# A change to a kernel

A Trainium2 kernel in Tile for eight cores. Each change is traced through the code before it is run; then its result is given, and at the end why.

## The inputs

From the reference program:

~~~python
D_MODEL = 1024
BATCH = 1
SEQ = 256
DEPTH = 2
CTX_LEN = 256
GRID_W = 64
ROPE_BASE = 10000.0
EPS = 1e-6
DA_HEADS = 4
DA_DIM = 64
DA_VDIM = 2 * DA_DIM
Q_BLOCK = 128
SW_HEADS = 8
SW_KV_HEADS = 2
SW_GROUP = SW_HEADS // SW_KV_HEADS
SW_DIM = 64
WINDOW = 128
RT_HEADS = 4
RT_KDIM = 64
RT_VDIM = 128
RT_CHUNK = 128
BRANCH_W = 512
N_BRANCH = 3
SPLIT_SIZES = (
    DA_HEADS * 2 * DA_DIM, DA_HEADS * 2 * DA_DIM, DA_HEADS * DA_VDIM,
    SW_HEADS * SW_DIM, SW_KV_HEADS * SW_DIM, SW_KV_HEADS * SW_DIM,
    RT_HEADS * RT_KDIM, RT_HEADS * RT_KDIM, RT_HEADS * RT_VDIM,
    RT_HEADS * RT_VDIM,
    N_BRANCH * D_MODEL,
)
D_IN = sum(SPLIT_SIZES)
N_EXPERTS = 16
N_GROUPS = 4
EXPERTS_PER_GROUP = N_EXPERTS // N_GROUPS
TOP_K = 2
D_EXPERT = 512
kernel_name = "hybrid_diffusion_trunk_diffattn_swa_retnet_groupmoe"
_drawn_inputs = setup_float32
def setup_float32(seed: int = 0) -> dict:
    key = jax.random.key(0)
    ks = jax.random.split(key, 24)
    nrm = lambda k, shape, s: jax.random.normal(k, shape, jnp.float32) * s
    L, D, E, F = DEPTH, D_MODEL, N_EXPERTS, D_EXPERT
    gamma_logit = jnp.log(2.0 ** (5.0 + jnp.arange(RT_HEADS, dtype=jnp.float32)) - 1.0)
    return {
        "x": nrm(ks[0], (BATCH, SEQ, D), 1.0),
        "c": nrm(ks[1], (BATCH, D), 1.0),
        "ctx": nrm(ks[2], (BATCH, CTX_LEN, D), 1.0),
        "c_ctx": nrm(ks[3], (D,), 1.0),
        "w_ada": nrm(ks[4], (L, D, 6 * D), 0.5 * D ** -0.5),
        "b_ada": nrm(ks[5], (L, 6 * D), 0.01),
        "norm_mix_g": 1.0 + nrm(ks[6], (L, D), 0.05),
        "norm_ffn_g": 1.0 + nrm(ks[7], (L, D), 0.05),
        "w_in": nrm(ks[8], (L, D, D_IN), D ** -0.5),
        "diff_lambda": nrm(ks[9], (L, 4, DA_DIM), 0.1),
        "diff_subln_g": 1.0 + nrm(ks[10], (L, DA_VDIM), 0.05),
        "swa_sink": nrm(ks[11], (L, SW_HEADS), 0.5),
        "ret_decay": gamma_logit + nrm(ks[12], (L, 2, RT_HEADS), 0.1),
        "ret_gn_g": 1.0 + nrm(ks[13], (L, RT_HEADS * RT_VDIM), 0.05),
        "w_branch": nrm(ks[14], (L, N_BRANCH, BRANCH_W, D), BRANCH_W ** -0.5),
        "w_out": nrm(ks[15], (L, D, D), D ** -0.5),
        "router_w": nrm(ks[16], (D, E), D ** -0.5),
        "router_b": nrm(ks[17], (E,), 0.01),
        "w_exp_gate": nrm(ks[18], (L, E, D, F), D ** -0.5),
        "w_exp_up": nrm(ks[19], (L, E, D, F), D ** -0.5),
        "w_exp_down": nrm(ks[20], (L, E, F, D), F ** -0.5),
        "final_g": 1.0 + nrm(ks[21], (D,), 0.05),
    }
def setup_float32(seed=0):
    import zlib
    import numpy as np
    out = dict(_drawn_inputs(seed))
    spreads = {}
    factors = {'swa_sink': 8.0}
    for name, (base, spread) in spreads.items():
        noise = np.random.default_rng([zlib.crc32(name.encode()), seed]).standard_normal(out[name].shape)
        drawn = base * np.exp(spread * noise) if base else spread * noise
        out[name] = jnp.asarray(drawn.astype(out[name].dtype))
    for name, factor in factors.items():
        out[name] = (out[name] * factor).astype(out[name].dtype)
    return out
def setup_inputs():
    return {k: jnp.asarray(v).astype(jnp.bfloat16) for k, v in setup_float32(0).items()}
~~~

## The kernel

This version passes the check below. Parts that the changes do not touch are left out, as marked.

~~~python
import math
import numpy as np
import ml_dtypes
from concourse import mybir, bass
BF = mybir.dt.bfloat16
F32 = mybir.dt.float32
ALU = mybir.AluOpType
AF = mybir.ActivationFunctionType
AX = mybir.AxisListType
G8 = [list(range(8))]
ALLC = ("core_a", "core_b", "hbm")
NBF = ml_dtypes.bfloat16
def input_shard_spec():
    return {
        "w_exp_gate": (None, ALLC, None, None),
        "w_exp_up": (None, ALLC, None, None),
        "w_exp_down": (None, ALLC, None, None),
        "w_out": (None, ALLC, None),
    }
def host_tables():
    t = {}
    eye = np.eye(128, dtype=np.float32)
# ... lines 23 to 29 left out
    slot = np.tile(np.arange(128, dtype=np.float32), (128, 1))
# ... lines 31 to 33 left out
    cols = np.tile(np.arange(64, dtype=np.float32), 4)
    ang = np.concatenate([rows[:, None] * inv, cols[:, None] * inv], axis=-1).astype(np.float32)
    cos = np.tile(np.cos(ang).T, (4, 1)).astype(np.float32)
    sin = np.tile(np.sin(ang).T, (4, 1)).astype(np.float32)
# ... lines 38 to 41 left out
    gp = np.tile(np.array([4, 3, 2, 1], np.float32), (128, 1))
# ... lines 43 to 78 left out
def kernel(tc, ins, outs):
    nc = tc.nc
    V, S, P, T, D = nc.vector, nc.scalar, nc.gpsimd, nc.tensor, nc.sync
    tabs = {k: nc.inline_tensor(np.ascontiguousarray(v), name="tb_" + k) for k, v in host_tables().items()}
    from contextlib import ExitStack
    with ExitStack() as es:
        es.enter_context(tc.manual_schedule(engines={mybir.EngineType.SP}))
        cp = es.enter_context(tc.sbuf_pool(name="cp", bufs=1))
        wp = es.enter_context(tc.sbuf_pool(name="wp", bufs=1))
        ap = es.enter_context(tc.sbuf_pool(name="ap", bufs=1))
        pp = es.enter_context(tc.psum_pool(name="pp", bufs=1))
        dp = es.enter_context(tc.tile_pool(name="dram", bufs=1, space=bass.MemoryType.DRAM))
        def big(shape, dt=F32):
            return pp.tile(shape, dt, name="big", tag="big", bufs=4)
        def trp(shape, dt=BF):
            return pp.tile(shape, dt, name="trp", tag="trp", bufs=2)
        def sm(shape):
            return pp.tile(shape, F32, name="sm", tag="sm", bufs=2)
# ... lines 97 to 101 left out
        def evac(out, in_, eng=None):
            _ev[0] ^= 1
            if eng == "v" or (eng is None and _ev[0]):
                V.tensor_copy(out, in_)
            else:
                S.activation(out, in_, AF.Copy)
# ... lines 108 to 111 left out
        DEP = mybir.DependencyInfo(mybir.DependencyClass.Sync, mybir.DependencyReason.DATA)
        ORD = mybir.DependencyInfo(mybir.DependencyClass.NoSync, mybir.DependencyReason.DATA)
        chain = []
        st8 = {}
        gate_ = [None, 0]
        def after(i, j):
            tc.add_manual_dep(i.ins, j.ins.name, ORD, reason="issue order")
        pfd = [6]
        def pf(out, in_):
            i = D.dma_start(out=out, in_=in_)
            if len(chain) >= pfd[0]:
                tc.add_manual_dep(i.ins, chain[-pfd[0]].ins.name, DEP, reason="bounded prefetch depth")
            if gate_[0] is not None:
                tc.add_manual_dep(i.ins, gate_[0].ins.name, DEP, reason="prefetch window")
                gate_[1] -= 1
                if gate_[1] == 0:
                    gate_[0] = None
            chain.append(i)
        def window(inst, depth):
            pfd[0] = depth
            gate_[0], gate_[1] = inst, depth
        def rsqrt(out, in_, n, eps, scale=1.0):
            x = ap.tile([128, 64], F32, name="nx", tag="nx", bufs=2)[:, 0:n]
            xh = ap.tile([128, 64], F32, name="nh", tag="nh", bufs=2)[:, 0:n]
            w = ap.tile([128, 64], F32, name="nw", tag="nw", bufs=2)[:, 0:n]
# ... lines 137 to 145 left out
        svA = cp.tile([32, 128], BF, name="svA")
        S.dma_start(out=svA[0:8, :], in_=ins["c"][0].rearrange("(k p) -> k p", p=128))
        S.dma_start(out=svA[8:16, :], in_=ins["c_ctx"][:].rearrange("(k p) -> k p", p=128))
        sp = cp.tile([128, 8], F32, name="sp")
        cb = cp.tile([128, 512], BF, name="cb")
        S.dma_start(out=cb[:], in_=tabs["cb"][:])
        s128 = sp[:, 4:5]
        ident, rot, tri, slot = cb[:, 0:128], cb[:, 128:256], cb[:, 256:384], cb[:, 384:512]
        def load_adaA(l):
            w = wp.tile([128, 8, 256], BF, name="wadaA", tag="wadaA", bufs=1)
            src = ins["w_ada"][l].rearrange("(k p) c -> p k c", p=128)[:, :, bass.ds(pid * 256, 256)]
            for k in range(0, 8, 4):
                pf(w[:, k:k + 4], src[:, k:k + 4])
            return w
        def load_adaB(l):
            w = wp.tile([128, 8, 512], BF, name="wadaB", tag="wadaB", bufs=1)
            src = ins["w_ada"][l].rearrange("(k p) c -> p k c", p=128)[:, :, bass.ds(pid * 512 + 2048, 512)]
            for k in range(0, 8, 2):
                pf(w[:, k:k + 2], src[:, k:k + 2])
            return w
# ... lines 166 to 168 left out
        xr = ap.tile([64, 1024], BF, name="xr", tag="h1")
        for z in range(2):
            D.dma_start(out=xr[32 * z:32 * z + 32, :], in_=ins["x" if z == 0 else "ctx"][0][bass.ds(pid * 32, 32), :])
        rdk = cp.tile([128, 4, 4], BF, name="rdk")
        D.dma_start(out=rdk[:], in_=ins["ret_decay"][:].rearrange("l f h -> (l f h)").unsqueeze(0).broadcast_to([128, 16]).rearrange("p (a h) -> p a h", h=4))
        D.dma_start(out=sp[:], in_=tabs["pf"][bass.ds(pid * 128, 128), :])
        es = ap.tile([64, 1152], BF, name="es", tag="vs")
        fgr = cp.tile([4, 256], BF, name="fgr")
        dl = ap.tile([128, 2, 4, 64], BF, name="dl", tag="cgs")
        snk = cp.tile([128, 2, 8], BF, name="snk")
        hgn = cp.tile([128, 2, 2, 128], BF, name="hgn")
        rwb = cp.tile([128, 8, 16], BF, name="rwb")
        rb = cp.tile([128, 16], BF, name="rb")
        def small_loads():
            D.dma_start(out=es[:], in_=tabs["es"][:])
            D.dma_start(out=fgr[:], in_=ins["final_g"][:].rearrange("(r f) -> r f", r=4))
            D.dma_start(out=dl[:].rearrange("p l a b -> p (l a b)"),
                        in_=ins["diff_lambda"][:].rearrange("l a b -> (l a b)").unsqueeze(0).broadcast_to([128, 512]))
            D.dma_start(out=snk[:].rearrange("p l h -> p (l h)"), in_=ins["swa_sink"][:].rearrange("l h -> (l h)").unsqueeze(0).broadcast_to([128, 16]))
            D.dma_start(out=hgn[:, 0].rearrange("p l f -> p (l f)"), in_=ins["diff_subln_g"][:].rearrange("l f -> (l f)").unsqueeze(0).broadcast_to([128, 256]))
            for l in range(2):
                D.dma_start(out=hgn[:, 1, l, :], in_=ins["ret_gn_g"][l:l + 1, bass.ds(hq * 128, 128)].broadcast_to([128, 128]))
            D.dma_start(out=rwb[:], in_=ins["router_w"][:].rearrange("(k p) e -> p k e", p=128))
            D.dma_start(out=rb[:], in_=ins["router_b"][:].unsqueeze(0).broadcast_to([128, 16]))
        sv = cp.tile([128, 128], BF, name="sv")
        V.memset(sv[:], 0.0)
        def load_win(l):
            src = ins["w_in"][l].rearrange("(k p) c -> p k c", p=128)
            wk = wp.tile([128, 8, 256], BF, name="wk", tag="wk", bufs=1)
            wq = wp.tile([128, 8, 320], BF, name="wq", tag="wq", bufs=1)
            wv = wp.tile([128, 8, 320], BF, name="wv", tag="wv", bufs=1)
            wc = wp.tile([128, 8, 128], BF, name="wc", tag="wc", bufs=1)
            wg = wp.tile([128, 8, 384], BF, name="wg", tag="wg", bufs=1)
            def ld(dst, off, n):
                h = 4 if n > 64 else 8
                for k in range(0, 8, h):
                    pf(dst[:, k:k + h], src[:, k:k + h, bass.ds(off, n)])
            ld(wk[:, :, 0:128], hq * 128 + 512, 128)
            ld(wk[:, :, 128:192], kvq * 64 + 2048, 64)
            ld(wk[:, :, 192:256], hq * 64 + 2560, 64)
            if l == 0:
                small_loads()
                D.dma_start(out=cr[:], in_=tabs["cr"][:])
                pfd[0] = 3
            ld(wq[:, :, 0:128], hq * 128, 128)
            ld(wq[:, :, 128:192], hq * 128 + 1536, 64)
            ld(wq[:, :, 192:256], hq * 64 + 2304, 64)
            ld(wq[:, :, 256:320], hq * 128 + 1600, 64)
            ld(wv[:, :, 0:128], hq * 128 + 1024, 128)
            ld(wv[:, :, 128:192], kvq * 64 + 2176, 64)
            ld(wv[:, :, 192:320], hq * 128 + 2816, 128)
            def rest():
                ld(wc[:], hq * 128 + 3328, 128)
                for b in range(3):
                    ld(wg[:, :, b * 128:(b + 1) * 128], pid * 128 + (3840 + b * 1024), 128)
            if l == 0:
                rope_tabs()
                st8["rest"] = rest
            else:
                rest()
            return wk, wq, wv, wc, wg
        def load_mid(l):
            wb = wp.tile([128, 3, 4, 128], BF, name="wb", tag="wb", bufs=1)
            wo = wp.tile([128, 1024], BF, name="wo", tag="wo", bufs=1)
            for b in range(3):
                pf(out=wb[:, b], in_=ins["w_branch"][l, b].rearrange("(k p) c -> p k c", p=128)[:, :, bass.ds(pid * 128, 128)])
            pf(out=wo[:], in_=ins["w_out"][l])
            return wb, wo
        def ld_exp(shape, src):
            t = wp.tile(shape, BF, name="we", tag="we", bufs=6)
            step = shape[1] // 4
            for k in range(0, shape[1], step):
                pf(t[:, k:k + step], src[:, k:k + step])
            return t
        def load_gu(l):
            r = []
            for e in range(2):
                a = ld_exp([128, 8, 512], ins["w_exp_gate"][l, e].rearrange("(k p) c -> p k c", p=128))
                b = ld_exp([128, 8, 512], ins["w_exp_up"][l, e].rearrange("(k p) c -> p k c", p=128))
                r.append((a, b))
            return r
        def load_dn(l):
            for e in range(2):
                ew[l][e] += (ld_exp([128, 4, 1024], ins["w_exp_down"][l, e].rearrange("(k p) c -> p k c", p=128)),)
        def vecs():
            for l in range(2):
                D.dma_start(out=sv[6 * l:6 * l + 2, :], in_=ins["b_ada"][l, bass.ds(pid * 256, 256)].rearrange("(i p) -> i p", p=128))
                D.dma_start(out=sv[6 * l + 2:6 * l + 6, :], in_=ins["b_ada"][l, bass.ds(pid * 512 + 2048, 512)].rearrange("(i p) -> i p", p=128))
                D.dma_start(out=sv[12 + 6 * l:14 + 6 * l, :], in_=ins["norm_mix_g"][l, bass.ds((pid % 4) * 256, 256)].rearrange("(i p) -> i p", p=128))
                D.dma_start(out=sv[14 + 6 * l:18 + 6 * l, :], in_=ins["norm_ffn_g"][l, bass.ds((pid % 2) * 512, 512)].rearrange("(i p) -> i p", p=128))
        cr = cp.tile([128, 512], F32, name="cr")
        cs = cr[:].rearrange("p (a b) -> p a b", a=2)
        sf = cp.tile([128, 256], F32, name="sf")
        csq = sf[:, 0:256].rearrange("p (a b) -> p a b", a=2)
        wmask = cp.tile([128, 256], BF, name="wmask")
        def rope_tabs():
            D.dma_start(out=sf[:], in_=tabs["sf"][bass.ds(sq * 128, 128), :])
            D.dma_start(out=wmask[:], in_=tabs["sb"][bass.ds(sq * 128, 128), :])
        win = [load_win(0), None]
        mid = [None, None]
        cf = cp.tile([128, 584], F32, name="cf")
        def loads2():
            st8["wB0"] = load_adaB(0)
            vecs()
            D.dma_start(out=cf[:], in_=tabs["cf"][:])
            st8["rest"]()
            mid[0] = load_mid(0)
            ew[0] = load_gu(0)
        ew = [None, None]
# ... lines 278 to 280 left out
        ones = cp.tile([128, 128], BF, name="ones")
# ... lines 282 to 284 left out
        svtA = cp.tile([128, 20], F32, name="svtA")
        V.tensor_copy(svtA[:], svpA[:, 0:20])
        tcd = cp.tile([128, 16], F32, name="tcd")
        S.activation(tcd[:], svtA[:, 0:16], AF.Tanh, scale=0.5)
        tc2 = cp.tile([128, 16], F32, name="tc2")
        P.tensor_scalar(tc2[:], tcd[:], 1.0, 0.5, ALU.add, ALU.mult)
        cnd = cp.tile([128, 16], F32, name="cnd")
        P.tensor_tensor(cnd[:], tc2[:], svtA[:, 0:16], ALU.mult)
        cond = cp.tile([128, 2, 2, 8], BF, name="cond")
        P.tensor_copy(cond[:, 0].rearrange("p a b -> p (a b)"), cnd[:])
        P.tensor_tensor(cond[:, 1].rearrange("p a b -> p (a b)"), cnd[:], cond[:, 0].rearrange("p a b -> p (a b)"), ALU.subtract)
        wd = [cp.tile([128, 4, 128], F32, name=f"wd{l}") for l in range(2)]
        dt = ap.tile([128, 2, 128], F32, name="dt", tag="snd0")
        P.iota(dt[:], [[-128, 2], [1, 128]], base=0, channel_multiplier=-1, allow_small_or_imprecise_dtypes=True)
        P.tensor_scalar(dt[:], dt[:], s128, None, ALU.add)
        dm = ap.tile([128, 2, 2, 128], BF, name="dm", tag="ho1")
        nd = ap.tile([128, 2, 2, 128], F32, name="nd", tag="snd1")
# ... lines 302 to 304 left out
        def decay_logs():
            rz = cp.tile([128, 4], F32, name="rz")
            V.tensor_copy(rz[:], rdk[:, :, bass.ds(vh, 1)].rearrange("p a h -> p (a h)"))
            ra = cp.tile([128, 4], F32, name="ra")
            S.activation(ra[:], rz[:], AF.Abs)
            S.activation(ra[:], ra[:], AF.Exp, scale=-1.0)
            y = cp.tile([128, 4], F32, name="ly")
            u = cp.tile([128, 4], F32, name="lu")
            V.tensor_scalar_add(u[:], ra[:], 1.0)
            V.tensor_scalar_mul(y[:], ra[:], 0.7)
            for it in range(2):
                ey = cp.tile([128, 4], F32, name=f"ey{it}")
                S.activation(ey[:], y[:], AF.Exp)
                n_, d_ = cp.tile([128, 4], F32, name=f"hn{it}"), cp.tile([128, 4], F32, name=f"hd{it}")
# ... lines 319 to 326 left out
        lg = cp.tile([128, 4], F32, name="lg")
        lg256 = cp.tile([128, 4], F32, name="lg256")
        nlg = cp.tile([128, 4], F32, name="nlg")
        decay_logs()
        def decay_consts():
            for l in range(2):
                t0 = ap.tile([128, 4, 128], F32, name="t0", tag="mt", bufs=2)
                t1 = ap.tile([128, 4, 128], F32, name="t1", tag="mu", bufs=1)
                f0, f1 = slice(2 * l, 2 * l + 1), slice(2 * l + 1, 2 * l + 2)
                S.activation(t0[:, 0:2], nd[:, 0], AF.Exp, scale=lg[:, f0])
                S.activation(t1[:, 0:2], nd[:, 1], AF.Exp, scale=lg[:, f1])
                S.activation(t0[:, 2:4], dt[:], AF.Exp, scale=lg[:, f0], bias=lg256[:, f0])
                S.activation(t1[:, 2:4], dt[:], AF.Exp, scale=nlg[:, f1], bias=lg256[:, f1])
                pool_(t0[:, 0:2], t0[:, 0:2], dm[:, 0], ALU.mult)
                P.tensor_tensor(t1[:, 0:2], t1[:, 0:2], dm[:, 1], ALU.mult)
                P.tensor_tensor(wd[l][:], t0[:], t1[:], ALU.add)
        modA = [cp.tile([128, 2, 8, 2], F32, name=f"modA{l}") for l in range(2)]
        modB = [cp.tile([128, 4, 8, 2], F32, name=f"modB{l}") for l in range(2)]
        dA1 = dp.tile([2, 2048], F32, name="dA1")
        dB = [dp.tile([2, 4096], F32, name=f"dB{l}") for l in range(2)]
        def exchange(dst, src, pat, kw, sizes=None):
            with tc.collective(replica_groups=G8, shared_outs=[dst], sems=1) as cc:
                i = cc.remote_dma_broadcast_einops(dst, src, remote_sem=cc.sems[0], sizes=sizes, **{kw: pat})
                w = cc.wait_inc(cc.sems[0], i, acquire=[dst])
            return w
        def exchange2(ds, ss, pat, kw, sizes=None):
            with tc.collective(replica_groups=G8, shared_outs=ds, sems=len(ds)) as cc:
                for n, (dst, src) in enumerate(zip(ds, ss)):
                    i = cc.remote_dma_broadcast_einops(dst, src, remote_sem=cc.sems[n], sizes=sizes, **{kw: pat})
                    w = cc.wait_inc(cc.sems[n], i, acquire=[dst])
            return w
        def ada_mm(w, nblk, first=None):
            pa = sm([128, nblk, 2, 2])
            for i in range(nblk):
                for k in range(8):
                    mm = T.matmul(pa[:, i], w[:, k, i * 128:(i + 1) * 128], cond[:, :, :, k], start=(k == 0), stop=(k == 7))
                    if first is not None:
                        after(mm, first)
            return pa
        def ada_fin(l, pa, nblk, bias, gain, iscol, dstt, dram, nm):
            bt = ap.tile([128, 2, nblk], F32, name=nm + "b", tag=nm + "b")
            V.tensor_scalar(bt[:, 0], bias, sp[:, iscol:iscol + 1], None, ALU.add)
            V.tensor_scalar(bt[:, 1], gain, sp[:, iscol:iscol + 1], sp[:, iscol + 1:iscol + 2], ALU.mult, ALU.add)
            mo = ap.tile([128, nblk, 2], F32, name=nm, tag=nm)
# ... lines 371 to 375 left out
            if dram is not None:
# ... lines 377 to 379 left out
                rows = ap.tile([4, 2, 128], F32, name="adar", tag="cgt")
# ... lines 381 to 388 left out
        natB = [None, None]
        def load_nat(l):
            nb = 2 - l
            n = wp.tile([128, nb, 4, 256], F32, name="natB", tag="natB", bufs=1)
            src = dB[l][0:nb, :].rearrange("z (m r f) -> r z m f", m=4, r=4)
            for a in range(2):
                for r in range(4):
                    D.dma_start(out=n[a * 64 + r * 16:a * 64 + r * 16 + 16].rearrange("p z m f -> p (z m) f"),
                                in_=src[r].rearrange("z m f -> (z m) f").unsqueeze(0).broadcast_to([16, 4 * nb, 256]))
            natB[l] = n
        def load_natA():
            n = wp.tile([128, 2, 2, 256], F32, name="natA", tag="natA", bufs=1)
            src = dA1[:].rearrange("z (m r f) -> r z m f", m=2, r=4)
            for a in range(2):
                for r in range(4):
                    D.dma_start(out=n[a * 64 + r * 16:a * 64 + r * 16 + 16].rearrange("p z m f -> p (z m) f"),
                                in_=src[r].rearrange("z m f -> (z m) f").unsqueeze(0).broadcast_to([16, 4, 256]))
            return n
        anchor = {}
        def gather_hT(hTs):
            h = [ap.tile([128, 8, 256], BF, name=f"h{z}", tag=f"h{z}") for z in range(2)]
            anchor["h1"] = exchange2([x[:].rearrange("p k (r i) -> p k r i", r=8) for x in h], hTs, "R p k i -> S p k R i", "repeat")
            return h
# ... lines 412 to 416 left out
        x2 = ap.tile([128, 8, 64], BF, name="x2", tag="cgt")
# ... lines 418 to 421 left out
        r0 = ap.tile([128, 64], F32, name="r0", tag="r0")
        rsqrt(r0[:], pn0[:], 64, 1e-6, 1.0 / 1024)
        xt = ap.tile([128, 8, 64], F32, name="xt", tag="mu")
        V.tensor_tensor(xt[:], xpt[:], r0[:].unsqueeze(1).broadcast_to([128, 8, 64]), ALU.mult)
        xo = cp.tile([128, 2, 256], F32, name="xo")
# ... lines 427 to 431 left out
        fg = cp.tile([128, 256], BF, name="fg")
# ... lines 433 to 435 left out
        rw = cp.tile([128, 8, 16], F32, name="rw")
# ... lines 437 to 439 left out
        for z in range(2):
            xz = xt[:, :, 32 * z:32 * z + 32]
            V.tensor_tensor(xz, xz, modA[0][:, 1, :, z:z + 1].broadcast_to([128, 8, 32]), ALU.mult)
            hT = ap.tile([128, 8, 32], BF, name="hT", tag="hT", bufs=2)
            hlast[0] = V.tensor_tensor(hT[:], xz, modA[0][:, 0, :, z:z + 1].broadcast_to([128, 8, 32]), ALU.add)
            hx.append(hT[:])
        hx = gather_hT(hx)
        svt = cp.tile([128, 24], F32, name="svt")
        lam = cp.tile([128, 2], F32, name="lam")
        nlam = cp.tile([128, 2], F32, name="nlam")
        gsub = cp.tile([128, 2, 128], F32, name="gsub")
        nsk = cp.tile([128, 2, 2], F32, name="nsk")
        skf = cp.tile([128, 2, 2], F32, name="skf")
        def pool_(*a):
            after(P.tensor_tensor(*a), anchor["h1"])
        def small_consts():
            lt1 = ap.tile([128, 2, 2, 64], F32, name="lt1", tag="mt", bufs=2)
            pool_(lt1[:], dl[:, :, 0:4:2, :], dl[:, :, 1:4:2, :], ALU.mult)
            ls = cp.tile([128, 4], F32, name="ls")
            V.tensor_reduce(ls[:].rearrange("p (a b) -> p a b", a=2), lt1[:], AX.X, ALU.add)
            le = cp.tile([128, 2, 2], F32, name="le")
            S.activation(le[:].rearrange("p a b -> p (a b)"), ls[:], AF.Exp)
            P.tensor_tensor(lam[:], le[:, :, 0], le[:, :, 1], ALU.subtract)
            lam_init = [0.8 - 0.6 * math.exp(-0.3 * l) for l in range(2)]
            for l in range(2):
                P.tensor_scalar(lam[:, l:l + 1], lam[:, l:l + 1], lam_init[l], 0.0, ALU.add, ALU.add)
                P.tensor_scalar(gsub[:, l, :], hgn[:, 0, l, :], 1.0 - lam_init[l], 0.0, ALU.mult, ALU.add)
            P.tensor_scalar(nlam[:], lam[:], -1.0, 0.0, ALU.mult, ALU.add)
            P.tensor_copy(skf[:], snk[:, :, bass.ds(ph2, 2)])
            P.tensor_scalar(nsk[:], skf[:], -1.0, 0.0, ALU.mult, ALU.add)
        rwz = [None, None]
        csb = [None, None]
        def router_consts(l):
            nb = 2 - l
            w = cp.tile([128, 2, 8, 16], F32, name=f"rwz{l}")
            pl = sm([64, 16])
            for z in range(nb):
                V.tensor_tensor(w[:, z], rw[:], modB[l][:, 2, :, z:z + 1].broadcast_to([128, 8, 16]), ALU.mult)
                for j in range(8):
                    T.matmul(pl[32 * z:32 * z + 32, :], modB[l][:, 1, j, z:z + 1].broadcast_to([128, 32]), rw[:, j, :], start=(j == 0), stop=(j == 7))
            c = cp.tile([64, 16], F32, name=f"csb{l}")
            V.tensor_copy(c[0:32 * nb], pl[0:32 * nb])
            rwz[l], csb[l] = w, c
        def mixers(l, hx, hooks):
            nb = 2 - l
            wk, wq, wv, wc, wg = win[l]
            ho = [ap.tile([128, 8, 128], BF, name=f"ho{z}", tag=f"ho{z}") for z in range(nb)]
            for z in range(nb):
                hoi = V.tensor_copy(ho[z][:], hx[z][:, :, bass.ds(vsq * 128, 128)])
            if l == 1:
                window(hoi, 5)
                mid[1] = load_mid(1)
                ew[1] = load_gu(1)
                load_dn(1)
            kr = ap.tile([128, 2, 512], BF, name="kr", tag="kr")
            pk = [big([128, 512]) for _ in range(2)]
            for z in range(2):
                for i in range(2):
                    for k in range(8):
                        mk = T.matmul(pk[i][:, z * 256:(z + 1) * 256], wk[:, k, i * 128:(i + 1) * 128], hx[z][:, k, :], start=(k == 0), stop=(k == 7))
                    evac(kr[:, i, z * 256:(z + 1) * 256], pk[i][:, z * 256:(z + 1) * 256])
                if z == 0:
                    mk0 = mk
            if l == 0:
                window(mk0, 5)
                loads2()
            wb, wo = mid[l]
            qr = [ap.tile([128, 3, 128], BF, name=f"qr{z}", tag=f"qr{z}") for z in range(nb)]
            def queries(z):
                pq = big([128, 3, 128])
                for i, (c0, c1) in enumerate(((0, 128), (128, 256), (256, 320))):
                    for k in range(8):
                        T.matmul(pq[0:c1 - c0, i, :], wq[:, k, c0:c1], ho[z][:, k, :], start=(k == 0), stop=(k == 7))
                V.tensor_scalar_mul(qr[z][:, 0:2, :], pq[:, 0:2, :], 0.125)
                S.activation(qr[z][0:64, 2, :], pq[0:64, 2, :], AF.Copy, scale=0.125)
            def rope(raw, tab, np_, n):
                pr = sm([128, 256])
                T.matmul(pr[0:np_, 0:n], rot[0:np_, 0:np_], raw, start=True, stop=True)
                t1 = ap.tile([128, 256], F32, name="rp1", tag="rp1", bufs=2)
                t2 = ap.tile([128, 256], F32, name="rp2", tag="rp2", bufs=2)
                m = raw.shape[1]
                w = n // m
                v1 = t1[0:np_, 0:n].rearrange("p (m w) -> p m w", m=m)
                v2 = t2[0:np_, 0:n].rearrange("p (m w) -> p m w", m=m)
                V.tensor_tensor(v1, raw, tab[0:np_, 0, :].unsqueeze(1).broadcast_to([np_, m, w]), ALU.mult)
                V.tensor_tensor(v2, pr[0:np_, 0:n].rearrange("p (m w) -> p m w", m=m), tab[0:np_, 1, :].unsqueeze(1).broadcast_to([np_, m, w]), ALU.mult)
                anchor["v"] = V.tensor_tensor(raw, v1, v2, ALU.add)
            vs = ap.tile([128, 4, 320], BF, name="vs", tag="vs")
            def values(t):
                pv = big([128, 512])
                for k in range(8):
                    anchor["pe"] = T.matmul(pv[:, 0:320], hx[t // 2][:, k, (t % 2) * 128:(t % 2) * 128 + 128], wv[:, k, :], start=(k == 0), stop=(k == 7))
                evac(vs[:, t, :], pv[:, 0:320])
            queries(0)
            rope(kr[:, 0:1, 0:256], cs, 128, 256)
            rope(kr[0:64, 1:2, 0:256], cs, 64, 256)
            hooks[2]()
            values(0)
# ... lines 538 to 543 left out
            def kt_of(z):
                return (0, 1, 2, 3) if z == 0 else (2, 3)
            so = [ap.tile([128, 3, 128], BF, name=f"so{z}", tag=f"so{z}") for z in range(nb)]
            oall = [ap.tile([128, 8, 384], BF, name=f"oall{z}", tag=f"oall{z}") for z in range(nb)]
            cgs = ap.tile([128, 2, 128], F32, name="cgs", tag="cgs")
            def scores(z, br):
                n = len(kt_of(z)) * 128
                off = 0 if z == 0 else 256
                p = ap.tile([128, 2, n], BF, name=f"p{br}", tag=f"p{br}{z}")
                st = ap.tile([128, 6], F32, name=f"st{br}", tag=f"st{br}", bufs=2)
# ... lines 554 to 586 left out
            def ret_scores(z):
                kts = kt_of(z)
                n = len(kts)
                ps = big([128, 4, 128])
                for i, kt in enumerate(kts):
                    T.matmul(ps[:, i, :], kr[64:128, 1, kt * 128:(kt + 1) * 128], qr[z][64:128, 1, :], start=True, stop=True)
                sT = ap.tile([128, 4, 128], BF, name="sT", tag="sT", bufs=2)
                V.tensor_tensor(sT[:, 0:n, :], ps[:, 0:n, :], wd[l][:, 0:n, :], ALU.mult)
                return sT
            def transposed(src, n):
                pt = trp([128, 4, 128])
                for i in range(n):
                    T.transpose(pt[:, i, :], src[:, i * 128:(i + 1) * 128], ident)
                aT = ap.tile([128, 4, 128], BF, name="aT", tag="aT", bufs=3)
                evac(aT[:, 0:n, :], pt[:, 0:n, :])
                return aT
            def out_da_ret(z, p, st, sT):
# ... lines 604 to 609 left out
                bst = ap.tile([128, 6], F32, name="bst", tag="bst", bufs=2)
                V.bn_stats(bst[:], po[:, 1, :])
                va = ap.tile([128, 8], F32, name="va", tag="va", bufs=2)
# ... lines 613 to 616 left out
                jk = ap.tile([128, 128], BF, name="djk", tag="djk", bufs=2)
                S.activation(jk[:], po[:, 0, :], AF.Square, scale=va[:, 3:4], accum_out=va[:, 2:3])
                rsqrt(va[:, 4:6], va[:, 1:3], 2, 1e-6)
                on = ap.tile([128, 2, 128], BF, name="don", tag="don", bufs=2)
                V.tensor_scalar(va[:, 5:6], va[:, 5:6], st[:, 4:5], None, ALU.mult)
                V.scalar_tensor_tensor(on[:, 0, :], po[:, 0, :], va[:, 5:6], gsub[:, l, :], ALU.mult, ALU.mult)
                rn = ap.tile([128, 128], F32, name="ron", tag="ron", bufs=2)
# ... lines 624 to 626 left out
            def out_sw(z, p, st):
                kts = kt_of(z)
                n = len(kts)
                po = sm([128, 2, 64])
                for m in range(2):
                    aT = transposed(p[:, m, :], n)
                    for i, kt in enumerate(kts):
                        T.matmul(po[:, m, :], aT[:, i, :], vs[:, kt, 128:192], start=(i == 0), stop=(i == n - 1))
                on = ap.tile([128, 2, 64], BF, name="won", tag="won", bufs=2)
                V.tensor_tensor(on[:], po[:], st[:, 4:6].unsqueeze(2).broadcast_to([128, 2, 64]), ALU.mult)
                return on
            def finish_o(z, on, wn):
                pt = trp([128, 3, 128])
                T.transpose(pt[:, 0, :], on[:, 0, :], ident)
                T.transpose(pt[:, 2, :], on[:, 1, :], ident)
                T.transpose(pt[:, 1, :], wn[:].rearrange("p a b -> p (a b)"), ident)
                evac(so[z][:], pt[:])
            def ret_gate():
                pcg = big([128, 512])
                for z in range(nb):
                    for k in range(8):
                        T.matmul(pcg[:, z * 128:(z + 1) * 128], ho[z][:, k, :], wc[:, k, :], start=(k == 0), stop=(k == 7))
                cgt = ap.tile([128, 256], F32, name="cgt", tag="cgt")
                Q = nb * 128
                S.activation(cgt[:, 0:Q], pcg[:, 0:Q], AF.Tanh, scale=0.5)
                V.scalar_tensor_tensor(cgs[:].rearrange("p a b -> p (a b)")[:, 0:Q], cgt[:, 0:Q], 1.0, pcg[:, 0:Q], ALU.add, ALU.mult)
                V.tensor_tensor(cgs[:, 0:nb, :], cgs[:, 0:nb, :], hgn[:, 1, l, :].unsqueeze(1).broadcast_to([128, nb, 128]), ALU.mult)
            gt = ap.tile([128, 3, nb, 256], F32, name="gt", tag="hN")
            def gate(b, z):
                pg = big([128, 512])
                for k in range(8):
                    T.matmul(pg[:, 0:256], wg[:, k, b * 128:(b + 1) * 128], hx[z][:, k, :], start=(k == 0), stop=(k == 7))
                S.activation(gt[:, b, z, :], pg[:, 0:256], AF.Tanh, scale=0.5)
            yT = [ap.tile([128, 2, 8, 16], BF, name=f"yT{z}", tag=f"yT{z}") for z in range(nb)]
            def merge(z):
                acc = [ap.tile([128, 256], F32, name=f"acc{b}", tag=f"acc{b}", bufs=1) for b in range(3)]
                for b in range(3):
                    pb = big([128, 512])
                    for h in range(4):
                        T.matmul(pb[:, 0:256], wb[:, b, h, :], oall[z][:, 2 * h:2 * h + 2, b * 128:(b + 1) * 128], start=(h == 0), stop=(h == 3))
                    V.scalar_tensor_tensor(acc[b][:], gt[:, b, z, :], 1.0, pb[:, 0:256], ALU.add, ALU.mult)
                    if b == 1:
                        V.tensor_tensor(acc[0][:], acc[0][:], acc[1][:], ALU.add)
                V.tensor_tensor(yT[z][:].rearrange("p a r q -> p r a q"), acc[0][:].rearrange("p (r a q) -> p r a q", r=8, a=2),
                                acc[2][:].rearrange("p (r a q) -> p r a q", r=8, a=2), ALU.add)
            def proj(z):
                snd = send_tile(z)
                for a in range(2):
                    for f in range(2):
                        pw = big([128, 512])
                        T.matmul(pw[:], yT[z][:, a].rearrange("p r q -> p (r q)"), wo[:, f * 512:(f + 1) * 512], start=True, stop=True)
                        evac(snd[:, a, f * 512:(f + 1) * 512], pw[:])
                return snd
# ... lines 680 to 710 left out
        def send_tile(z):
            return ap.tile([128, 2, 1024], BF, name=f"snd{z}", tag=f"snd{z}")
        def a2a(snds):
            rcv = [ap.tile([128, 8, 256], BF, name=f"rcv{z}", tag=f"h{z}") for z in range(len(snds))]
            exchange2([x[:] for x in rcv], [x[:].rearrange("p a (r f) -> p (a r) f", r=4) for x in snds], "R (S q) b f -> S (b q) R f", "rearrange", sizes={"q": 16})
            return rcv
        def residual(l, z, rcv, m):
            pr = big([128, 512])
            for r in range(8):
                T.matmul(pr[:, 0:256], ident, rcv[:, r, :], start=(r == 0), stop=(r == 7))
            t = ap.tile([128, 256], F32, name="rt", tag="rt", bufs=2)
            V.tensor_tensor(t[:], pr[:, 0:256], natB[l][:, z, m, :], ALU.mult)
            V.tensor_tensor(xo[:, z, :], xo[:, z, :], t[:], ALU.add)
        def stats(z, tok, pool=True):
            ssp = ap.tile([128, 1], F32, name="ssp", tag="ssp", bufs=2)
            jk = ap.tile([128, 256], BF, name="sjk", tag="sjk", bufs=2)
# ... lines 727 to 732 left out
            w = ap.tile([128, 2], F32, name="stw", tag="stw", bufs=2)
            r = ap.tile([128, 2], F32, name="str", tag="str", bufs=2)
# ... lines 735 to 740 left out
        def norm_mod(z, r, gs, sh, ho, E=None):
            t = ap.tile([128, 256], F32, name="nt", tag="rt", bufs=2)
            V.scalar_tensor_tensor(t[:], xo[:, z, :], r[:, 0:1], gs, ALU.mult, ALU.mult)
            (E or V).tensor_tensor(ho[:, z, :], t[:], sh, ALU.add)
        def gather_h(z, ho):
            pt = trp([128, 2, 128])
            for jj in range(2):
                T.transpose(pt[:, jj, :], ho[:, z, jj * 128:(jj + 1) * 128], ident)
            hT = ap.tile([128, 8, 32], BF, name="hT", tag="hT", bufs=2)
            for jj in range(2):
                evac(hT[:, jj:8:2, :].rearrange("p r (a q) -> p a r q", a=2), pt[:, jj, :].rearrange("p (a r q) -> p a r q", a=2, r=4))
            return hT[:]
        def logits(l, z, pl):
            pt = trp([128, 2, 128], F32)
            for jj in range(2):
                T.transpose(pt[:, jj, :], xo[:, z, jj * 128:(jj + 1) * 128], idf)
            xT = ap.tile([128, 8, 32], F32, name="xT", tag="sT", bufs=2)
            for jj in range(2):
                evac(xT[:, jj:8:2, :].rearrange("p r (a q) -> p a r q", a=2), pt[:, jj, :].rearrange("p (a r q) -> p a r q", a=2, r=4))
            for j in range(8):
                T.matmul(pl[32 * z:32 * z + 32, :], xT[:, j, :], rwz[l][:, z, j, :], start=(j == 0), stop=(j == 7))
        def router(l, sc):
            n = 64 // (l + 1)
            A = lambda nm, f: ap.tile([64, f], F32, name=nm, tag=nm)
# ... lines 765 to 769 left out
            gtm = ap.tile([64, 16, 4], F32, name="r_gt", tag="r_gt")
            eqm = ap.tile([64, 16, 4], F32, name="r_eq", tag="r_eq")
# ... lines 772 to 792 left out
            cw = ap.tile([64, 16], F32, name="r_cb", tag="r_cb")
            V.tensor_scalar_mul(cw[0:n], ws[0:n], gm[0:n, 0:1])
            return cw
        def moe(l, rcvs):
            nb = 2 - l
            CAP = 112 if l == 0 else 96
            T_ = nb * 32
            A = nb * 2
            N = nb * 256
            pl = sm([64, 16])
            hn = ap.tile([128, 2, 256], BF, name="hn", tag="hn")
            sc = ap.tile([64, 16], F32, name="r_sc", tag="r_sc")
            for z in range(nb):
                residual(l, z, rcvs[z], 0)
                r = stats(z, True, z == nb - 1)
                logits(l, z, pl)
                zp = slice(32 * z, 32 * z + 32)
                V.scalar_tensor_tensor(sc[zp], pl[zp], r[zp, 1:2], csb[l][zp], ALU.mult, ALU.add)
                S.activation(sc[zp], sc[zp], AF.Exp, scale=-1.0)
                norm_mod(z, r, natB[l][:, z, 2, :], natB[l][:, z, 1, :], hn)
            cw = router(l, sc)
            hN = ap.tile([128, 4, 1024], BF, name="hN", tag="hN", bufs=1)
            ca = ap.tile([128, 4, 16], F32, name="ca", tag="ca")
            with tc.collective(replica_groups=G8, shared_outs=[hN[:, 0:A, :], ca[:, 0:A, :]], sems=2) as cc:
                i0 = 0
                for z in range(nb):
                    i0 += cc.remote_dma_broadcast_einops(hN[:, 2 * z:2 * z + 2, :].rearrange("p a (r f) -> p (a r) f", r=4), hn[:, z, :], remote_sem=cc.sems[0],
                                                         repeat="R (b q) f -> S (R q) b f", sizes={"q": 16})
                i1 = cc.remote_dma_broadcast_einops(ca[:, 0:A, :], cw[0:T_, :], remote_sem=cc.sems[1], repeat="R (a q) f -> S (R q) a f", sizes={"q": 16})
                cc.wait_inc(cc.sems[0], i0, acquire=[hN[:, 0:A, :]])
                cc.wait_inc(cc.sems[1], i1, acquire=[ca[:, 0:A, :]])
            w2 = ap.tile([128, 4, 2], F32, name="w2", tag="w2")
            w2i = V.tensor_copy(w2[:, 0:A, :], ca[:, 0:A, bass.ds(vp2, 2)])
            sel = ap.tile([128, 4, 2], F32, name="selm", tag="selm")
            V.tensor_scalar(sel[:, 0:A], w2[:, 0:A], 0.0, None, ALU.is_gt)
            whl = ap.tile([128, 4, 2, 2], BF, name="whl", tag="whl")
            V.tensor_copy(whl[:, 0:A, :, 0], w2[:, 0:A])
            V.tensor_tensor(whl[:, 0:A, :, 1], w2[:, 0:A], whl[:, 0:A, :, 0], ALU.subtract)
            pre = ap.tile([128, 2, 5, 2], BF, name="pre", tag="pre")
            V.memset(pre[:, 1, 0, :], 0.0)
            V.tensor_copy(pre[:, 0, 0:A, :], sel[:, 0:A])
            for a in range(A):
                V.tensor_tensor(pre[:, 1, a + 1, :], pre[:, 1, a, :], sel[:, a, :], ALU.add)
            pq = sm([128, 5, 2])
            pqi = T.matmul(pq[:, 0:A, :], tri, pre[:, 0, 0:A, :], start=True, stop=False)
            T.matmul(pq[:, 0:A, :], ones[:], pre[:, 1, 0:A, :], start=False, stop=True)
            pos = ap.tile([128, 4, 2], F32, name="pos", tag="pos")
            V.tensor_copy(pos[:, 0:A], pq[:, 0:A])
            pc = sm([128, 2])
            T.matmul(pc[:], ones[:], pre[:, 1, A, :], start=True, stop=True)
            snd = [send_tile(z) for z in range(nb)]
            def one_pass(base):
                Sg = ap.tile([128, 4, 2, CAP], BF, name="Sg", tag="p00")
                if base:
                    posb = ap.tile([128, 4, 2], F32, name="posb", tag="posb")
                    V.tensor_scalar_add(posb[:, 0:A], pos[:, 0:A], -float(base))
                else:
                    posb = pos
                for a in range(A):
                    for e in range(2):
                        V.tensor_scalar(Sg[:, a, e, :], slot[:, 0:CAP], posb[:, a, e:e + 1], sel[:, a, e:e + 1], ALU.is_equal, ALU.mult)
                pws = sm([128, 2, 2])
                for e in range(2):
                    for a in range(A):
                        T.matmul(pws[0:CAP, e, :], Sg[:, a, e, :], whl[:, a, e, :], start=(a == 0), stop=(a == A - 1))
                wsl = ap.tile([128, 2], F32, name="wsl", tag="wsl")
                V.tensor_reduce(wsl[0:CAP, :], pws[0:CAP], AX.X, ALU.add)
                hg = ap.tile([128, 8, 2 * CAP], BF, name="hg", tag="oall0")
                for j2 in range(4):
                    pg = big([128, 2, 256])
                    for jj in range(2):
                        j = 2 * j2 + jj
                        for a in range(A):
                            T.matmul(pg[:, jj, 0:2 * CAP], hN[:, a, j * 128:(j + 1) * 128], Sg[:, a].rearrange("p e s -> p (e s)"), start=(a == 0), stop=(a == A - 1))
                    evac(hg[:, 2 * j2:2 * j2 + 2, :], pg[:, :, 0:2 * CAP])
                he = ap.tile([128, 2, 4, CAP], BF, name="he", tag="kr")
                eo = ap.tile([128, 2, 1024], BF, name="eo", tag="oall1")
                swT = ap.tile([128, 2, 512], BF, name="swT", tag="vs")
                for e in range(2):
                    wa, wu, _ = ew[l][e]
                    pg, pu = big([128, 4, 128]), big([128, 4, 128])
                    for (w, p) in ((wa, pg), (wu, pu)):
                        for f in range(4):
                            for k in range(8):
                                T.matmul(p[:, f, 0:CAP], w[:, k, f * 128:(f + 1) * 128], hg[:, k, e * CAP:(e + 1) * CAP], start=(k == 0), stop=(k == 7))
                    t = ap.tile([128, 4, CAP], F32, name="mt", tag="mt", bufs=2)
                    g2 = pg[:, :, 0:CAP]
                    S.activation(t[:], g2, AF.Tanh, scale=0.5)
                    u = ap.tile([128, 4, CAP], F32, name="mu", tag="mu", bufs=1)
                    V.scalar_tensor_tensor(u[:], t[:], 1.0, g2, ALU.add, ALU.mult)
                    V.scalar_tensor_tensor(he[:, e], u[:], 0.5, pu[:, :, 0:CAP], ALU.mult, ALU.mult)
                if base == 0 and l == 0:
                    ada1(pqi)
                for e in range(2):
                    pt = trp([128, 4, 128])
                    for a in range(A):
                        T.transpose(pt[0:CAP, a, :], Sg[:, a, e, :], ident)
                    evac(swT[0:CAP, e, 0:N], pt[0:CAP, 0:A].rearrange("p a b -> p (a b)"))
                for e in range(2):
                    for hf_ in range(2):
                        pd = big([128, 512])
                        for f in range(4):
                            T.matmul(pd[0:CAP, :], he[:, e, f, :], ew[l][e][2][:, f, hf_ * 512:(hf_ + 1) * 512], start=(f == 0), stop=(f == 3))
                        if hf_:
                            V.tensor_scalar(eo[0:CAP, e, hf_ * 512:(hf_ + 1) * 512], pd[0:CAP, :], wsl[0:CAP, e:e + 1], None, ALU.mult)
                        else:
                            S.activation(eo[0:CAP, e, hf_ * 512:(hf_ + 1) * 512], pd[0:CAP, :], AF.Copy, scale=wsl[0:CAP, e:e + 1])
                for a in range(A):
                    for f in range(2):
                        pw = big([128, 512])
                        for e in range(2):
                            T.matmul(pw[:], swT[0:CAP, e, a * 128:(a + 1) * 128], eo[0:CAP, e, f * 512:(f + 1) * 512], start=(e == 0), stop=(e == 1))
                        dst = snd[a // 2][:, a % 2, f * 512:(f + 1) * 512]
                        if base:
                            V.tensor_tensor(dst, dst, pw[:], ALU.add)
                        else:
                            evac(dst, pw[:])
            cf1 = ap.tile([128, 1], F32, name="cf1", tag="cf1")
            ci = ap.tile([128, 1], mybir.dt.int32, name="ci", tag="ci")
            V.tensor_reduce(cf1[:], pc[:], AX.X, ALU.max)
            V.tensor_copy(ci[:], cf1[:])
            one_pass(0)
            if l == 0:
                natA = load_natA()
                window(w2i, 5)
                win[1] = load_win(1)
                st8["natA"] = natA
            cv = nc.values_load(ci[0:1, 0:1], min_val=0, max_val=512, skip_runtime_bounds_check_because="a count of at most 512 tokens")
            with tc.If(cv > CAP):
                for b in range(1, (N + CAP - 1) // CAP):
                    one_pass(CAP * b)
            return a2a(snd)
        def hook_adaB0():
            svp = trp([128, 128])
            after(T.transpose(svp[:], sv[:], ident), anchor["pe"])
            V.tensor_copy(svt[:], svp[:, 0:24])
            pa = ada_mm(st8["wB0"], 4, anchor["pe"])
            ada_fin(0, pa, 4, svt[:, 2:6], svt[:, 14:18], 2, modB[0], dB[0], "moB")
            load_nat(0)
            pfd[0] = 2
            load_dn(0)
            st8["wA"], st8["wB"] = load_adaA(1), load_adaB(1)
        def hook_router0():
            router_consts(0)
        def ada1(first):
            pa = ada_mm(st8["wA"], 2, first)
            ada_fin(1, pa, 2, svt[:, 6:8], svt[:, 18:20], 0, modA[1], dA1, "moA")
            pa = ada_mm(st8["wB"], 4, first)
            ada_fin(1, pa, 4, svt[:, 8:12], svt[:, 20:24], 2, modB[1], dB[1], "moB")
            router_consts(1)
        def hook_consts():
            decay_consts()
            small_consts()
        hooks = [(hook_adaB0, hook_router0, hook_consts), (lambda: None, lambda: None, lambda: None)]
        for l in range(2):
            nb = 2 - l
            rc = mixers(l, hx, hooks[l])
            rc = moe(l, rc)
            for z in range(nb):
                residual(l, z, rc[z], 3)
            if l == 0:
                load_nat(1)
                natA = st8["natA"]
                hn = ap.tile([128, 2, 256], BF, name="hn", tag="hn")
                hx = []
                for z in range(2):
                    r = stats(z, False, z == 1)
                    norm_mod(z, r, natA[:, z, 1, :], natA[:, z, 0, :], hn)
                    hx.append(gather_h(z, hn))
                hx = gather_hT(hx)
        r = stats(0, False)
        fo = ap.tile([128, 256], BF, name="fo", tag="hn")
        V.scalar_tensor_tensor(fo[:], xo[:, 0, :], r[:, 0:1], fg[:], ALU.mult, ALU.mult)
        fall = [wp.tile([32, 8, 512], BF, name=f"fall{c}", tag="we", bufs=6) for c in range(2)]
        with tc.collective(replica_groups=G8, shared_outs=[f[:] for f in fall], sems=2) as cc:
            inc = [0, 0]
            for c in range(2):
                for a in range(2):
                    inc[c] += cc.remote_dma_broadcast_einops(fall[c][a * 16:a * 16 + 16], fo[a * 64 + c * 32:a * 64 + c * 32 + 32, :], remote_sem=cc.sems[c], repeat="R (r q) f -> S q R (r f)", sizes={"q": 16})
            for c in range(2):
                cc.wait_inc(cc.sems[c], inc[c], acquire=[fall[c][:]])
        for c in range(2):
            (D if c == 0 else S).dma_start(out=outs[0][0].rearrange("(r p) d -> p r d", p=32)[:, :, c * 512:(c + 1) * 512], in_=fall[c][:])
~~~

## The check

Each version is built for the chip and then run in the instruction-level simulator with its race detector on. The run must end, and the outputs must be finite and agree with the reference within bounds. A version can fail by a data race, a semaphore race, a deadlock, NaN or inf, wrong values, a read of memory that it has not written, or a refusal by the build. The simulator fills memory that was never written with NaN and refuses most reads of bytes that still belong to an earlier tile. Tile gives a tile its slot at its first write; tiles of one tag take their slots in the order in which the code first writes them, while other ready work may be reordered; a deadlock over slots is found when the kernel is built.

## Change 1, to the kernel above

~~~diff
--- before.py
+++ after.py
@@ -488,7 +488,6 @@
                 hoi = V.tensor_copy(ho[z][:], hx[z][:, :, bass.ds(vsq * 128, 128)])
             if l == 1:
                 window(hoi, 5)
-                mid[1] = load_mid(1)
                 ew[1] = load_gu(1)
                 load_dn(1)
             kr = ap.tile([128, 2, 512], BF, name="kr", tag="kr")
@@ -841,6 +840,10 @@
             pc = sm([128, 2])
             T.matmul(pc[:], ones[:], pre[:, 1, A, :], start=True, stop=True)
             snd = [send_tile(z) for z in range(nb)]
+            if l == 0:
+                window(w2i, 3)
+                win[1] = load_win(1)
+                mid[1] = load_mid(1)
             def one_pass(base):
                 Sg = ap.tile([128, 4, 2, CAP], BF, name="Sg", tag="p00")
                 if base:
@@ -913,10 +916,7 @@
             V.tensor_copy(ci[:], cf1[:])
             one_pass(0)
             if l == 0:
-                natA = load_natA()
-                window(w2i, 5)
-                win[1] = load_win(1)
-                st8["natA"] = natA
+                st8["natA"] = load_natA()
             cv = nc.values_load(ci[0:1, 0:1], min_val=0, max_val=512, skip_runtime_bounds_check_because="a count of at most 512 tokens")
             with tc.If(cv > CAP):
                 for b in range(1, (N + CAP - 1) // CAP):
~~~

### Trace

1. Hunks.
 - Hunk 1, `mixers`, l = 1: removes `mid[1] = load_mid(1)`. Tags `wb` and `wo` (bufs=1) and four `pf` calls leave this place. `window(hoi, 5)` now gates the loads of tag `we`.
 - Hunk 2, `moe`, l = 0, ahead of `one_pass`: adds `window(w2i, 3)`, `load_win(1)` (tags `wk`, `wq`, `wv`, `wc`, `wg`) and `load_mid(1)`.
 - Hunk 3, after `one_pass(0)`: the old window and `load_win(1)` go, and `load_natA()` is stored directly into `st8["natA"]`.

2. Names. `w2i` is bound by `w2i = V.tensor_copy(w2[:, 0:A, :], ca[...])`, above the new block. `win` and `mid` are lists of `kernel`, assigned by index, so no local binding hides them. `mixers` reads `wb, wo = mid[l]` for l = 1 after `moe(0)` has returned, so `mid[1]` holds the pair. `natA` was a local of `moe` with no other use there; the layer loop takes `natA = st8["natA"]`. Names close.

3. Does `load_mid(1)` overwrite weights of layer 0 still in use? `wb` is read in `merge` by `wb[:, b, h, :]`, and `wo` in `proj` by `wo[:, f * 512:...]`. Both functions belong to `mixers`, and `rc = mixers(l, hx, hooks[l])` returns before `moe(l, rc)` begins. The calls themselves lie in left-out lines 680 to 710, still inside `mixers`. The new tiles are therefore first written, in code order, after every layer-0 reader, and with bufs=1 each write waits for the old tile's release. Nothing in `one_pass` names `wb` or `wo`.

4. Same question for `load_win(1)`. The readers are the key, query, value, `ret_gate` and `gate` matmuls, all in `mixers`. Its move across `one_pass(0)` passes no reader of these tags. For l = 1, `small_loads`, `pfd[0] = 3` and `rope_tabs` are skipped, and `rest()` runs at once, so no constant tile is rewritten and `cs`, `sf` and `wmask` stay.

5. Window counts. `window(w2i, 3)` sets `pfd[0] = 3` and the gate to 3. The first three `pf` (two halves of the first `wk` piece, one half of the second) each depend on `w2i`; the gate then becomes None. The first also depends on `chain[-3]`, a piece of `load_adaB(1)`, whose four pieces end the earlier chain. A middle load depends on the DMA three before it. `load_mid(1)` ends with `wo`, dependent on the first of the three `wb` pieces. In layer 1, `window(hoi, 5)` gates five `pf`: four of the first gate weight and one of the first up weight. Every edge points backwards.

6. Can the SP queue lock? `manual_schedule` names SP, so these loads stand in code order there. They now precede `load_natA`, and perhaps DMAs within the partly left-out `ada_fin`. The head waits for `w2i`, which needs `ca` from all cores. The sends of `ca` are written before `w2i` on each core, so no core's send of `ca` lies behind its own new loads. The remaining waits are slot releases by layer-0 matmuls and older DMAs. None needs `one_pass`, `dA1` or `natA`. The queue then reaches anything `ada1` may place on SP. No cycle appears, across cores either.

7. Does `load_natA` still read filled DRAM? `dA1` is handed to `ada_fin(1, pa, 2, ..., dA1, "moA")` in `ada1`, called in `one_pass(0)` when `base == 0 and l == 0`. `load_natA()` still follows `one_pass(0)`, so the read is recorded after the writer. The writing lines of `ada_fin` are left out but untouched. The natA-before-window order carried no data: `load_win` reads only `ins`.

8. Tag `we`, bufs=6: gate/up of layer 0 takes four, down two, then four, two and two `fall` tiles. The order is unchanged. Layer-1 loads still come after the `tc.If` block, whose `one_pass` calls may read the old experts. The new loads stand outside that block and before it.

9. Legality and neighbours. All added DMAs run from HBM inputs to SBUF with the existing shapes; no tile is added, so space does not grow. The Trainium skill's DMA page says that order on one queue is no completion order. Here each matmul of layer 1 reads tiles by their own handles, so Tile gives it a wait on the loading DMA rather than trusting queue order. Loads into distinct column slices of `wk` do not overlap.

10. Weighing. The change shifts prefetch earlier, at smaller depth. The riskiest new access is the write of layer-1 `wb` and `wo` during `moe(0)`; it is closed by `rc = mixers(l, hx, hooks[l])`, which holds all old readers, with bufs=1 tags. The next risk, SP blocking ahead of the `ada1` exchange, closes because the gate `w2i` needs only earlier work. The forecast is a pass, with a small remainder for the hidden body of `ada_fin`.

Verdict before the run: it passes the check (chance of passing: 90 in 100).

### Result

The version passed the check.

## Why change 1 passed

A near version deadlocked:

~~~text
concourse.bass_interp.DeadlockException: Deadlock detected!
Tile natB_1645 (needed by I-1646, InstDMACopy from kernel.py::396) is waiting for a slot of tag 'natB' (without tag= or offset=, a tile's tag is its name) of pool 'wp' (bufs=1); all of that tag's slots are held by natB_623.
If the tiles on a line above must be live at the same time, raise bufs= for their tag or give some of them another tag.
Core 0, ins I-1647, InstDMACopy from kernel.py::396 deadlocked waiting for instruction I-1646, InstDMACopy from kernel.py::396 to start in instruction I-1647
[cut]
~~~

From that version to this one:

~~~diff
--- before.py
+++ after.py
@@ -918,5 +918,4 @@
             if l == 0:
                 st8["natA"] = load_natA()
-                load_nat(1)
             cv = nc.values_load(ci[0:1, 0:1], min_val=0, max_val=512, skip_runtime_bounds_check_because="a count of at most 512 tokens")
             with tc.If(cv > CAP):
@@ -953,4 +952,5 @@
                 residual(l, z, rc[z], 3)
             if l == 0:
+                load_nat(1)
                 natA = st8["natA"]
                 hn = ap.tile([128, 2, 256], BF, name="hn", tag="hn")
~~~

The place that could most easily break is the `natB` tag: `natB` is allocated with `tag="natB", bufs=1`, so layer 1's tile can take the slot only after every reader of layer 0's tile. The last such reader is `residual(l, z, rc[z], 3)`, which multiplies by `natB[l][:, z, m, :]` after `moe(0)` has returned. In this version `load_nat(1)` stands below that loop, so the slot is free by then.

The near version called `load_nat(1)` right after `load_natA()` inside `moe(0)`. Its message says so: `natB_1645` waits for the one slot, held by `natB_623`. In the printed code only `load_nat` allocates this tag, and its one other call is `load_nat(0)`, so the holder is layer 0's tile, which `residual(l, z, rc[z], 3)` has still to read. SP is in `manual_schedule`, so the load keeps its code-order place on that queue, ahead of the `tc.If` block, while the reader that would free the slot is written after that block. The deciding rule is slot lifetime under `bufs=1`, taken from the code and the message.

The diff's own moves obey the same rule: layer 0's `wk`, `wq`, `wv`, `wc`, `wg`, `wb` and `wo` serve `mixers`, which returns before `moe(0)` starts, and layer 1's are read only in the next `mixers`. `load_natA()` stays after `one_pass(0)`, whose `ada1` call passes `dA1` to `ada_fin`.

The trace in hindsight. One detail of step 5 is false: it calls the third gated load one half of the second `wk` piece, but `h = 4 if n > 64 else 8` loads that 64-column piece with a single DMA, so the third gated load is the whole piece. The gate still covers three loads, and the verdict does not turn on this. Steps 3 and 4 decided the forecast: all readers of the reloaded tags lie in `mixers`, ahead of the new loads. Step 5's gate and depth counts, 3 and then 5, agree with `window` and `pf`. Step 8's count for `we` agrees with the code. The trace never followed `natB`, the tag on which the near version locked; its `load_nat(1)` was untouched by this diff, so the omission costs nothing here. Steps 3, 6 and 7 leaned in part on left-out lines: the `merge` and `proj` calls, and the body of `ada_fin`. The pass settles in the simulator the doubt about SP blocking ahead of `ada1`; a chip run is not run.

To carry over. When a load into a `bufs=1` tag moves earlier on a queue kept in code order, find the last reader of the tile that holds the slot, and check that it is written before the moved load.
